# A change to a kernel

A Trainium2 kernel in Tile. Each change is traced through the code before it is run; then its result is given, and at the end why.

## The inputs

From the reference program:

~~~python
D_MODEL = 1024
BATCH = 1
SEQ = 512
DEPTH = 2
BLOCK = 128
HEAD_DIM = 64
N_HEADS_FOX = 16
N_HEADS_DIL = 16
WIDTH_FOX = N_HEADS_FOX * HEAD_DIM
WIDTH_DIL = N_HEADS_DIL * HEAD_DIM
DIL_PATTERNS = ((128, 1), (512, 4), (2048, 16))
N_HEADS_RET = 4
RET_QK_DIM = 256
RET_V_DIM = 512
RET_CHUNK = 128
ROT_BASE = 10000.0
EPS = 1e-6
NEG = -1e30
N_EVEN = (DEPTH + 1) // 2
N_ODD = DEPTH // 2
EVEN_IN = 4 * WIDTH_FOX + N_HEADS_FOX + 4 * WIDTH_DIL
EVEN_MIX = WIDTH_FOX + WIDTH_DIL
ODD_IN = 2 * N_HEADS_RET * RET_QK_DIM + 2 * N_HEADS_RET * RET_V_DIM
ODD_MIX = N_HEADS_RET * RET_V_DIM
kernel_name = "hybrid_fox_dilated_retention_trunk"
f32 = jnp.float32
_drawn_inputs = setup_inputs
def setup_inputs(seed: int = 0) -> dict:
    key = jax.random.key(seed)
    ks = jax.random.split(key, 12)
    x = jax.random.normal(ks[0], (BATCH, SEQ, D_MODEL), f32)
    even_norm = 1.0 + 0.02 * jax.random.normal(ks[1], (N_EVEN, D_MODEL), f32)
    even_w_in = jax.random.normal(ks[2], (N_EVEN, D_MODEL, EVEN_IN), f32) * D_MODEL ** -0.5
    even_b_f = jax.random.uniform(ks[3], (N_EVEN, N_HEADS_FOX), f32, 1.0, 5.0)
    even_w_out = jax.random.normal(ks[4], (N_EVEN, EVEN_MIX, D_MODEL), f32) * EVEN_MIX ** -0.5
    odd_norm = 1.0 + 0.02 * jax.random.normal(ks[5], (N_ODD, D_MODEL), f32)
    odd_w_in = jax.random.normal(ks[6], (N_ODD, D_MODEL, ODD_IN), f32) * D_MODEL ** -0.5
    odd_w_out = jax.random.normal(ks[7], (N_ODD, ODD_MIX, D_MODEL), f32) * ODD_MIX ** -0.5
    final_norm = 1.0 + 0.02 * jax.random.normal(ks[8], (D_MODEL,), f32)
    return {"x": x, "even_norm": even_norm, "even_w_in": even_w_in, "even_b_f": even_b_f,
            "even_w_out": even_w_out, "odd_norm": odd_norm, "odd_w_in": odd_w_in,
            "odd_w_out": odd_w_out, "final_norm": final_norm}
def setup_inputs(seed=0):
    import zlib
    import numpy as np
    out = dict(_drawn_inputs(seed))
    spreads = {}
    factors = {'even_norm': 6.559,
     'final_norm': 8.992,
     'odd_norm': 8.0,
     'odd_w_in': 2.768,
     'odd_w_out': 2.772}
    for name, (base, spread) in spreads.items():
        noise = np.random.default_rng([zlib.crc32(name.encode()), seed]).standard_normal(out[name].shape)
        drawn = base * np.exp(spread * noise) if base else spread * noise
        out[name] = __import__('jax').numpy.asarray(drawn.astype(out[name].dtype))
    for name, factor in factors.items():
        out[name] = (out[name] * factor).astype(out[name].dtype)
    return out
~~~

## The kernel

This version passes the check below.

~~~python
from contextlib import ExitStack
import numpy as np
import concourse.bass as bass
from concourse import mybir
from concourse._compat import with_exitstack
F32 = mybir.dt.float32
F32R = mybir.dt.float32r
AF = mybir.ActivationFunctionType
ALU = mybir.AluOpType
PSUM = bass.MemoryType.PSUM
P = 128
S = 512
D = 1024
KT = D // P
NT = S // P
EPS = 1e-6
WCH = 1088
WARM = 5
ORDER = "DFFFFDDD"
OUTS = {1: (0,), 2: (1,), 3: (2,), 4: (3,), 5: (4,), 7: (5,)}
MASKED = 1e30
OFF = (0, 128, 384, 768)
OFFT = (0, 512, 896, 1152)
TRI = 1280
def _tables():
    p = np.arange(P)[:, None]
    g = np.arange(S)[None, :]
    ident = np.eye(P, dtype=np.float32)
    d = p - g + 384
    mult = ((d >= 0) & (d <= 128)).astype(np.int64)
    mult += (d >= 0) & (d % 4 == 0)
    mult += (d >= 0) & (d % 16 == 0)
    dil = np.where(mult > 0, -np.log(np.maximum(mult, 1).astype(np.float64)), MASKED).astype(np.float32)
    causal = np.where(np.arange(P)[None, :] <= p, 0.0, MASKED).astype(np.float32)
    half = 128
    inv = (np.float32(1.0) / (np.float32(10000.0) ** np.linspace(0.0, 1.0, half, dtype=np.float32))).astype(np.float32)
    ang = (np.arange(S, dtype=np.float32)[None, :] * inv[:, None]).astype(np.float32)
    rot = np.stack([np.cos(ang.astype(np.float64)), np.sin(ang.astype(np.float64))], axis=1).astype(np.float32)
    lg = np.log1p(-np.power(np.float32(2.0), np.float32(-5.0) - np.arange(4, dtype=np.float32))).astype(np.float32)
    rel = (g - p).astype(np.float64)
    dec = np.where(rel[:, None, :] >= 0,
                   np.exp(lg.astype(np.float64)[None, :, None] * np.maximum(rel, 0.0)[:, None, :]),
                   0.0) / 16.0
    return {"ident": ident, "dil": dil, "causal": causal, "rot": rot, "dec": dec.astype(np.float32)}
@with_exitstack
def trunk(ctx: ExitStack, tc, x, even_norm, even_w_in, even_b_f, even_w_out,
          odd_norm, odd_w_in, odd_w_out, final_norm, ident_d, dil_d, causal_d, rot_d, dec_d, out):
    nc = tc.nc
    pe, act, dve, pool = nc.tensor, nc.scalar, nc.vector, nc.gpsimd
    dma = nc.sync.dma_start
    keep = ctx.enter_context(tc.tile_pool(name="keep", bufs=1))
    wp = ctx.enter_context(tc.tile_pool(name="wp", bufs=3))
    sm = ctx.enter_context(tc.tile_pool(name="sm", bufs=4))
    sm.tile([P, 96], F32, tag="pad", name="pad_sm", bufs=1)
    pp = ctx.enter_context(tc.tile_pool(name="pp", bufs=3, space=PSUM))
    ps_s = ctx.enter_context(tc.tile_pool(name="ps_s", bufs=2, space=PSUM))
    ps_t = ctx.enter_context(tc.tile_pool(name="ps_t", bufs=2, space=PSUM))
    ps_o = ctx.enter_context(tc.tile_pool(name="ps_o", bufs=1, space=PSUM))
    def r32(ap):
        return ap.bitcast(F32)
    keep.tile([P, 32], F32, name="pad_keep")
    xres = keep.tile([P, NT, D], F32, name="xres")
    xT = keep.tile([P, 2, KT, S], F32R, name="xT")
    xsrc = x[0].rearrange("(t p) d -> p t d", p=P)
    ident = keep.tile([P, P], F32, name="ident")
    grow = wp.tile([1, WCH], F32, tag="wl", name="grow")[:, 0:D]
    dma(out=grow, in_=even_norm[0].rearrange("(o d) -> o d", o=1))
    dma(out=xres[:, 0, :], in_=xsrc[:, 0, :])
    dma(out=ident, in_=ident_d)
    small = keep.tile([P, 64], F32, name="small")
    one = small[:, 0:1]
    gain1 = small[:, 8:8 + KT]
    pool.memset(one, 1.0)
    act.activation(one, one, AF.Sqrt)
    eps = small[:, 1:2]
    pool.memset(eps, EPS)
    def norm_gain(g_row, pool_, tag):
        g = pool_.tile([P, D], F32, tag=tag, name="gain")
        dma(out=g, in_=g_row.partition_broadcast(P))
        return g
    def rstd_of(v):
        sd = sm.tile([P, 1], F32, tag="sd", name="sd")
        act.activation(sd, v, AF.Sqrt)
        r = sm.tile([P, 1], F32, tag="rs", name="rs")
        dve.reciprocal(r, sd)
        e = sm.tile([P, 1], F32, tag="re", name="re")
        dve.scalar_tensor_tensor(e, r, v, r, ALU.mult, ALU.mult)
        dve.tensor_scalar(e, e, -0.5, 1.5, ALU.mult, ALU.add)
        dve.tensor_tensor(r, r, e, ALU.mult)
        return r
    def row_scale(t, junk):
        ss = sm.tile([P, 1], F32, tag="ss", name="ss")
        act.activation(junk, xres[:, t, :], AF.Square, accum_out=ss)
        v = sm.tile([P, 1], F32, tag="var", name="var")
        dve.tensor_scalar(v, ss, 1.0 / D, EPS, ALU.mult, ALU.add)
        return rstd_of(v)
    H = D // 2
    def half_stats(st, t, c, junk):
        ss = sm.tile([P, 1], F32, tag="ss", name="ss")
        act.activation(junk, xres[:, t, c * H:(c + 1) * H], AF.Square, accum_out=ss)
        v = sm.tile([P, 1], F32, tag="var", name="var")
        dve.tensor_scalar(v, ss, 1.0 / D, st["v"] if c else EPS, ALU.mult, ALU.add)
        st["v"] = v
        if c:
            st["r"] = rstd_of(v)
    def rms(t, gain, dst):
        dve.scalar_tensor_tensor(dst, xres[:, t, :], row_scale(t, dst), gain, ALU.mult, ALU.mult)
    def split(hi, lo, src, scale=1.0):
        act.activation(hi, src, AF.Copy, scale=scale)
        if isinstance(scale, float) and scale == 1.0:
            dve.tensor_tensor(lo, src, r32(hi), ALU.subtract)
        else:
            dve.scalar_tensor_tensor(lo, src, scale, r32(hi), ALU.mult, ALU.subtract)
    def transpose_tile(t, xn):
        for q in range(2):
            ps = ps_t.tile([P, 4, P], F32, tag="t", name="ps_xt")
            for k in range(4):
                kt = 4 * q + k
                pe.transpose(ps[:, k, :], xn[:, kt * P:(kt + 1) * P], ident)
            dst = xT[:, :, 4 * q:4 * q + 4, t * P:(t + 1) * P]
            split(dst[:, 0], dst[:, 1], ps)
    plan, loaded, ready, late = [], [], [], {}
    count = dict(split=0, used=0)
    def load_next():
        if plan:
            src, *how = plan.pop(0)
            raw = wp.tile([P, src.shape[0] // P, src.shape[1]], F32, tag="raw", name="w_raw")
            dma(out=raw, in_=src.rearrange("(k p) c -> p k c", p=P))
            loaded.append((raw, *how))
    def split_next():
        if loaded:
            raw, de, tiles, kt0 = loaded.pop(0)
            shape = list(raw.shape)
            if tiles:
                h, l = tiles(shape)
            else:
                n, at = (16, 0) if de == "f" else (0, 8 if de == "v" else 0)
                h, l = (wp.tile([P, WCH], F32R, tag=tag, name=name)[:, at:at + 1024 + n * shape[1]].rearrange(
                    "p (k c) -> p k c", k=shape[1]) for tag, name in (("wh", "w_h"), ("wl", "w_l")))
            src, h_, l_ = raw, h, l
            if de == "f":
                fw = late["fw"].pop(0)
                split(h[:, :, 256:], l[:, :, 256:], fw)
                h_, l_ = h[:, :, 0:256], l[:, :, 0:256]
            elif de is True:
                src = raw.rearrange("p k (f two) -> p k two f", two=2)
                h_, l_ = (z.rearrange("p k (two f) -> p k two f", two=2) for z in (h, l))
            if kt0 is not None:
                for k in range(shape[1]):
                    split(h_[:, k], l_[:, k], src[:, k], scale=gain1[:, kt0 + k:kt0 + k + 1])
            else:
                n = shape[1] // 2
                for i in range(2):
                    sl = slice(i * n, (i + 1) * n)
                    split(h_[:, sl], l_[:, sl], src[:, sl])
            ready.append((h, l))
            count["split"] += 1
        load_next()
    def weights():
        if len(ready) < 3:
            split_next()
        count["used"] += 1
        return ready.pop(0)
    MM = 0.216
    def three(ps, ah, al, bh, bl, first, last):
        pe.matmul(ps, lhsT=ah, rhs=bh, start=first, stop=False)
        pe.matmul(ps, lhsT=ah, rhs=bl, start=False, stop=False)
        pe.matmul(ps, lhsT=al, rhs=bh, start=False, stop=last)
    def proj_features(w, c0, done, deinterleave=False, gain=False):
        chunks = [(w[kc * 512:(kc + 1) * 512, c0:c0 + 256], deinterleave, None, 4 * kc if gain else None)
                  for kc in range(2)]
        def work():
            ps = [pp.tile([P, S], F32, tag="p", name=f"pf{b}") for b in range(2)]
            for kc in range(2):
                h, l = weights()
                for b in range(2):
                    for k in range(4):
                        kt = kc * 4 + k
                        cs = slice(b * P, (b + 1) * P)
                        three(ps[b], h[:, k, cs], l[:, k, cs], xT[:, 0, kt, :], xT[:, 1, kt, :],
                              kt == 0, kt == KT - 1)
                        if kt == KT - 1:
                            done(b, ps[b])
                        yield 3 * MM
        return chunks, work(), 48 * MM
    def proj_tokens(w, c0, done, by_tile=False, gain=False):
        chunks = [(w[kc * 512:(kc + 1) * 512, c0:c0 + 256], "v", None, 4 * kc if gain else None)
                  for kc in range(2)]
        def work():
            ps = [pp.tile([P, 2, 256], F32, tag="p", name=f"pt{b}") for b in range(2)]
            ws = [weights() for _ in range(2)] if by_tile else []
            for o in range(NT if by_tile else 2):
                if not by_tile:
                    ws.append(weights())
                for i in range(2 if by_tile else NT):
                    t, kc = (o, i) if by_tile else (i, o)
                    h, l = ws[kc]
                    for k in range(4):
                        kt = kc * 4 + k
                        ts_ = slice(t * P, (t + 1) * P)
                        three(ps[t // 2][:, t % 2, :], xT[:, 0, kt, ts_], xT[:, 1, kt, ts_], h[:, k, :], l[:, k, :],
                              kt == 0 and t % 2 == 0, kt == KT - 1 and t % 2 == 1)
                        if kt == KT - 1 and t % 2 == 1:
                            done(t // 2, ps[t // 2])
                        yield 1.5 * MM
        return chunks, work(), 48 * MM
    def fourth(shape):
        return [late["wpool"].tile(shape, F32R, tag=f"w{n}", name=f"w_{n}") for n in "hl"]
    def proj_more(w, c0, done):
        chunks = [(w[kc * 512:(kc + 1) * 512, c0:c0 + 256], "f", None, None) for kc in range(2)]
        def work():
            ws = [weights() for _ in range(2)]
            for t in range(NT):
                ps = pp.tile([P, S], F32, tag="p", name="pm")[:, 0:272]
                ts_ = slice(t * P, (t + 1) * P)
                for kt in range(KT):
                    h, l = ws[kt // 4]
                    three(ps, xT[:, 0, kt, ts_], xT[:, 1, kt, ts_], h[:, kt % 4, :], l[:, kt % 4, :],
                          kt == 0, kt == KT - 1)
                    if kt == KT - 1:
                        done(t, ps)
                    yield 1.6 * MM
        return chunks, work(), 51 * MM
    def proj_wide(w, c0, done):
        chunks = [(w[kc * 256:(kc + 1) * 256, c0:c0 + 512], False, fourth if kc == 3 else None, 2 * kc)
                  for kc in range(4)]
        def work():
            first, ws = count["used"], []
            for o in range(2):
                ps = [pp.tile([P, S], F32, tag="p", name="pw") for _ in range(2)]
                for kc in range(4):
                    if o == 0:
                        if count["split"] < first + 4:
                            split_next()
                        count["used"] += 1
                        ws.append(ready.pop(0))
                    h, l = ws[kc]
                    for i in range(2):
                        t = 2 * o + i
                        ts_ = slice(t * P, (t + 1) * P)
                        for k in range(2):
                            kt = 2 * kc + k
                            three(ps[i], xT[:, 0, kt, ts_], xT[:, 1, kt, ts_], h[:, k, :], l[:, k, :],
                                  kt == 0, kt == KT - 1)
                            if kt == KT - 1:
                                done(t, ps[i])
                            yield 3 * MM
                    if o and (kc < 3 or (loaded and loaded[0][2])):
                        split_next()
        return chunks, work(), 96 * MM
    def out_proj(y, w, rows, by_tile=None, homes={}, halves=False):
        nc_, nk = len(rows), 2 * len(rows)
        chunks = [(w[r:r + 256, cq * 512:(cq + 1) * 512], False, homes.get(nc_ * cq + i), None)
                  for cq in range(2) for i, r in enumerate(rows)]
        def one(t, cq, ws, c0=0, n=512):
            ps = pp.tile([P, 512], F32, tag="p", name="po")[:, 0:n]
            for k in range(nk):
                h, l = ws[k // 2]
                yh, yl = y(k // 2)
                ts_ = slice(t * P, (t + 1) * P)
                three(ps, yh[:, k % 2, ts_], yl[:, k % 2, ts_], h[:, k % 2, c0:c0 + n], l[:, k % 2, c0:c0 + n],
                      k == 0, k == nk - 1)
                if k == nk - 1:
                    at = cq * 512 + c0
                    xr = xres[:, t, at:at + n]
                    dve.tensor_tensor(xr, ps, xr, ALU.add)
                    if by_tile:
                        by_tile(t, at, at + n)
                yield 3 * MM * n / 512
        def work():
            if by_tile is None:
                for cq in range(2):
                    ws = [weights() for _ in range(nc_)]
                    for t in range(NT):
                        yield from one(t, cq, ws)
            else:
                ws = [[weights() for _ in range(nc_)] for cq in range(2)]
                for t in range(NT):
                    for cq in range(2):
                        if halves and (t, cq) == (NT - 1, 1):
                            yield from one(t, cq, ws[cq], 0, 256)
                            yield from one(t, cq, ws[cq], 256, 256)
                        else:
                            yield from one(t, cq, ws[cq])
        return chunks, work(), 24 * nk * MM
    def interleave(steps, fillers, upto=None):
        total = sum(f[2] for f in fillers)
        spent, n = 0.0, len(steps)
        flow = (c for f in fillers for c in f[1])
        for i, step in enumerate(steps):
            step()
            share = upto[i] if upto else (i + 1) / n
            while spent < total * share - 0.3:
                c = next(flow, None)
                if c is None:
                    break
                spent += c
        for _ in flow:
            pass
    win, win1 = even_w_in[0], odd_w_in[0]
    R = []
    for hd in range(4):
        r = dict(hd=hd)
        qk = [proj_features(win1, c0 + 256 * hd, lambda b, ps, r=r, n=n: late["rotate"](r, n)(b, ps), True, True)
              for n, c0 in (("k", 1024), ("q", 0))]
        v, g = ([proj_wide(win1, c0 + 512 * hd, lambda t, ps, r=r, n=n: late[n](r, t, ps))]
                for n, c0 in (("v", 2048), ("g", 4096)))
        if hd == 0:
            v = [proj_tokens(win1, 2048 + 256 * c, lambda b, ps, r=r, c=c: late["v0"](r, c)(b, ps), by_tile=c == 0,
                             gain=True)
                 for c in range(2)]
        r["proj"] = v + qk + g if hd == 0 else qk + g + v
        r["out"] = out_proj(lambda i, r=r: [z[:, 2 * i:2 * i + 2] for z in r["y"]], odd_w_out[0],
                            [512 * hd, 512 * hd + 256],
                            by_tile=(lambda t, a, b: late["final"](t, a, b)) if hd == 3 else None,
                            homes={3: fourth} if hd == 3 else {}, halves=hd == 3)
        R.append(r)
    fillers1 = R[0]["proj"] + [f for n in range(4) for f in (([R[n - 1]["out"]] if n else [])
                                                             + (R[n + 1]["proj"] if n < 3 else []))] + [R[3]["out"]]
    plan1 = [c for f in fillers1 for c in f[0]]
    with ExitStack() as l0:
        cst = l0.enter_context(tc.tile_pool(name="cst0", bufs=1))
        qp = l0.enter_context(tc.tile_pool(name="qp", bufs=5))
        gp = l0.enter_context(tc.tile_pool(name="gp", bufs=2))
        ap_ = l0.enter_context(tc.tile_pool(name="ap", bufs=4))
        cst.tile([P, 48], F32, name="pad_cst")
        dil = cst.tile([P, S], F32, name="dil")
        causal = cst.tile([P, P], F32, name="causal")
        bf = cst.tile([P, 16], F32, name="bf")
        fw = cst.tile([P, KT, 16], F32, name="fw")
        late["fw"] = [fw[:, 0:4], fw[:, 4:8]]
        def load_constants():
            dma(out=dil, in_=dil_d)
            dma(out=causal, in_=causal_d)
            dma(out=bf, in_=even_b_f[0].partition_broadcast(P))
            dma(out=fw, in_=win[:, 4096:4112].rearrange("(k p) c -> p k c", p=P))
            dma(out=gain1, in_=odd_norm[0].rearrange("(k p) -> p k", p=P))
        c_th = cst.tile([P, NT, 16], F32, name="c_th")
        c_dram = l0.enter_context(tc.tile_pool(name="cdram", bufs=1, space=bass.MemoryType.DRAM)).tile(
            [16, S], F32, name="c_dram")
        fg = {}
        def forget_z(t, ps):
            if t == 0:
                fg["t"] = ap_.tile([P, 8, NT * 16], F32, tag="bias", name="fg", bufs=3)
            dve.tensor_tensor(fg["t"][:, 0, t * 16:(t + 1) * 16], ps, bf, ALU.add)
        def forget_gates():
            place = dict(f_z=0, f_nz=1, f_mz=2, f_na=3, f_e=4, f_den=5, f_rec=6, f_s=7, f_s2=0, f_pol=1, f_lf=3)
            def tl(n):
                return fg["t"][:, place[n], :]
            zz = tl("f_z")
            nz = tl("f_nz")
            dve.tensor_scalar(nz, zz, -1.0, None, ALU.mult)
            mz = tl("f_mz")
            dve.tensor_scalar(mz, zz, 0.0, None, ALU.min)
            na = tl("f_na")
            dve.tensor_tensor(na, zz, nz, ALU.min)
            e = tl("f_e")
            act.activation(e, na, AF.Exp)
            den = tl("f_den")
            dve.tensor_scalar(den, e, 2.0, None, ALU.add)
            rec = tl("f_rec")
            dve.reciprocal(rec, den)
            s = tl("f_s")
            dve.tensor_tensor(s, e, rec, ALU.mult)
            s2 = tl("f_s2")
            dve.tensor_tensor(s2, s, s, ALU.mult)
            pol = tl("f_pol")
            dve.tensor_scalar(pol, s2, 1.0 / 21.0, None, ALU.mult)
            for n in (19, 17, 15, 13, 11, 9, 7, 5, 3):
                dve.scalar_tensor_tensor(pol, pol, 1.0 / n, s2, ALU.add, ALU.mult)
            dve.scalar_tensor_tensor(pol, pol, 1.0, s, ALU.add, ALU.mult)
            lf = tl("f_lf")
            dve.scalar_tensor_tensor(lf, pol, -2.0, mz, ALU.mult, ALU.add)
            fg["lf"] = lf
        def forget_sums():
            lf = fg["lf"]
            c_hs = ap_.tile([16, S], F32, tag="bias", name="c_hs", bufs=3)
            lt = ps_t.tile([16, S], F32, tag="t", name="ps_lt")
            for t in range(NT):
                pe.transpose(lt[:, t * P:(t + 1) * P], lf[:, t * 16:(t + 1) * 16], ident)
            lfs = ap_.tile([16, S], F32, tag="bias", name="lfs", bufs=3)
            dve.tensor_copy(lfs, lt)
            zero = ap_.tile([16, S], F32, tag="cs", name="zero16", bufs=2)
            pool.memset(zero, 0.0)
            dve.tensor_tensor_scan(c_hs, lfs, zero, 0.0, ALU.add, ALU.add)
            dma(out=c_dram, in_=c_hs)
            fg["c"] = c_hs
        def forget_turn():
            c_hs = fg["c"]
            ct = ps_t.tile([P, NT, 16], F32, tag="t", name="ps_ct")
            for t in range(NT):
                pe.transpose(ct[:, t, :], c_hs[:, t * P:(t + 1) * P], ident[0:16, 0:16])
            dve.tensor_scalar(c_th, ct, -1.0, None, ALU.mult)
        def evac_k(store):
            def done(b, ps):
                ka = qp.tile([P, S], F32R, tag="k", name="ka", bufs=6)
                kb = qp.tile([P, S], F32R, tag="k", name="kb", bufs=6)
                for k, own, other in ((ka, slice(0, 64), slice(64, 128)), (kb, slice(64, 128), slice(0, 64))):
                    act.activation(k[own, :], ps[own, :], AF.Copy)
                    dve.tensor_tensor(k[other, :], ps[own, :], r32(k[own, :]), ALU.subtract)
                store.extend([ka, kb])
            return done
        def evac_q(store):
            def done(b, ps):
                qa = qp.tile([P, 2, S], F32R, tag="q", name="qa")
                qb = qp.tile([P, 2, S], F32R, tag="q", name="qb")
                split(qa[:, 0, :], qa[:, 1, :], ps, scale=-0.125)
                dma(out=r32(qb[64:128, :, :]), in_=r32(qa[64:128, :, :]))
                dma(out=r32(qb[0:64, 0, :]), in_=r32(qa[64:128, 1, :]))
                dma(out=r32(qb[0:64, 1, :]), in_=r32(qa[64:128, 0, :]))
                dma(out=r32(qa[64:128, 0, :]), in_=r32(qa[0:64, 1, :]))
                dma(out=r32(qa[64:128, 1, :]), in_=r32(qa[0:64, 0, :]))
                store.extend([qa, qb])
            return done
        def evac_v(store):
            def done(b, ps):
                if b == 0:
                    store.append(gp.tile([P, NT, 4, P], F32R, tag="v", name="v"))
                vv = store[0][:, 2 * b:2 * b + 2].rearrange("p t (h e) (c d) -> p (t h) (e c) d", e=2, c=2)
                split(vv[:, :, 0::3], vv[:, :, 1:3], ps.rearrange("p t (h e d) -> p (t h) e d", e=2, d=64))
            return done
        def evac_more(store):
            def done(t, ps):
                if t == 0:
                    store.append(gp.tile([P, NT, 4, P], F32R, tag="v", name="v"))
                vv = store[0][:, t].rearrange("p (h e) (c d) -> p h (e c) d", e=2, c=2)
                split(vv[:, :, 0::3], vv[:, :, 1:3], ps[:, 0:256].rearrange("p (h e d) -> p h e d", e=2, d=64))
                forget_z(t, ps[:, 256:272])
                if t == NT - 1:
                    forget_gates()
            return done
        def evac_gate(store):
            def done(b, ps):
                if b == 0:
                    store.append(gp.tile([P, 2, S], F32, tag="gate", name="gate"))
                dve.tensor_copy(store[0][:, b, :], ps)
                if b == 1:
                    act.activation(store[0], store[0], AF.Silu)
            return done
        def softmax_block(hs, i):
            n = P * (i + 1)
            q, k = hs["q"], hs["k"]
            ps = ps_s.tile([P, S], F32, tag="s", name="ps_s")
            qs = slice(i * P, (i + 1) * P)
            pe.matmul(ps[:, 0:n], lhsT=q[:, 0, qs], rhs=k[:, 0:n], start=True, stop=False)
            pe.matmul(ps[:, 0:n], lhsT=q[:, 1, qs], rhs=k[:, 0:n], start=False, stop=True)
            st = sm.tile([P, 3], F32, tag="st", name="st", bufs=8)
            pi = ap_.tile([P, n], F32, tag=f"p{i}", name="pi", bufs=2)
            dve.tensor_tensor_reduce(pi[:, 0:n], ps[:, 0:n], hs["bias"](i), 1.0, 3e38, ALU.add, ALU.min,
                                     st[:, 0:1])
            act.activation(pi[:, 0:n], pi[:, 0:n], AF.Exp, bias=st[:, 0:1], scale=-1.0, accum_out=st[:, 1:2])
            dve.reciprocal(st[:, 2:3], st[:, 1:2])
            pool.tensor_scalar(pi[:, 0:n], pi[:, 0:n], st[:, 2:3], 1.0, ALU.mult, ALU.mult)
            hs["p"][i] = pi
        def transpose_block(hs, j):
            n = S - P * j
            pt = ps_t.tile([P, S], F32, tag="t", name="ps_pt")
            for i in range(j, NT):
                pe.transpose(pt[:, (i - j) * P:(i - j + 1) * P], hs["p"][i][:, j * P:(j + 1) * P], ident)
            th = ap_.tile([P, n], F32R, tag=f"pth{j}", name="pth", bufs=1)
            tl = ap_.tile([P, n], F32R, tag=f"ptl{j}", name="ptl", bufs=1)
            split(th[:, 0:n], tl[:, 0:n], pt[:, 0:n])
            hs["pt"][j] = th, tl
        def pv_block(hs, j):
            n = S - P * j
            if j == 0:
                hs["o"] = ps_o.tile([P, S], F32, tag="o", name="ps_o")
            po, v = hs["o"], hs["v"][:, j, hs["hd"], :]
            th, tl = hs["pt"][j]
            pe.matmul(po[:, j * P:S], lhsT=v, rhs=th[:, 0:n], start=(j == 0), stop=False)
            pe.matmul(po[:, j * P:S], lhsT=v, rhs=tl[:, 0:n], start=False, stop=(j == NT - 1))
        def finish_head(hs):
            g, (pair, e), po = hs["g"], divmod(hs["hd"], 2), hs["o"]
            if e == 0:
                g["y"] = ap_.tile([P, S], F32, tag="y", name="y", bufs=1)
                g["tmp"] = ap_.tile([P, S], F32, tag="tmp", name="tmp", bufs=1)
                if pair == 0:
                    g["yh"] = gp.tile([P, 2, S], F32R, tag="yh", name="yh", bufs=3)
                    g["yl"] = gp.tile([P, 2, S], F32R, tag="yl", name="yl", bufs=3)
            y, tmp = g["y"], g["tmp"]
            stay, move = (slice(0, 64), slice(64, 128)) if e == 0 else (slice(64, 128), slice(0, 64))
            act.activation(tmp[stay, :], po[move, :], AF.Copy)
            dve.tensor_tensor(y[stay, :], po[stay, :], tmp[stay, :], ALU.add)
            if e == 1:
                pool.tensor_tensor(y, y, g["gate"][0][:, pair, :], ALU.mult)
                split(g["yh"][:, pair, :], g["yl"][:, pair, :], y)
        def fox_bias(head):
            made = {}
            def make(i):
                if "cs" not in made:
                    made["cs"] = ap_.tile([P, S], F32, tag="cs", name="cs", bufs=2)
                    dma(out=made["cs"], in_=c_dram[head, :].partition_broadcast(P))
                n = P * (i + 1)
                row = ap_.tile([P, S], F32, tag="bias", name="bias", bufs=3)
                pool.tensor_scalar(row[:, 0:n], made["cs"][:, 0:n], 1.0, c_th[:, i, head:head + 1],
                                   ALU.mult, ALU.add)
                pool.tensor_tensor(row[:, n - P:n], row[:, n - P:n], causal, ALU.add)
                made[i] = row[:, 0:n]
            return make, made.__getitem__
        def dil_bias(head):
            return (lambda i: None), (lambda i: dil[:, 384 - P * i:S])
        G = []
        for kind in ORDER:
            j = sum(g["kind"] == kind for g in G)
            if kind == "D":
                base, bias, h0, r0 = [4112 + 1024 * i + 256 * j for i in range(4)], dil_bias, 0, 1024 + 256 * j
            else:
                base, bias, h0, r0 = [1024 * i + 256 * j for i in range(4)], fox_bias, 4 * j, 256 * j
            g = dict(kind=kind, q=[], k=[], v=[], gate=[], r0=r0, heads=[])
            cq, ck, cv, cg = base
            with_f = kind == "F" and j == 0
            g["proj"] = [proj_more(win, cv, evac_more(g["v"])) if with_f else
                         proj_tokens(win, cv, evac_v(g["v"]), by_tile=not G),
                         proj_features(win, ck, evac_k(g["k"])), proj_features(win, cq, evac_q(g["q"]))]
            g["gproj"] = proj_features(win, cg, evac_gate(g["gate"]))
            for hd in range(4):
                make, get = bias(h0 + hd)
                g["heads"].append(dict(g=g, hd=hd, make=make, bias=get, p={}, pt={}))
            G.append(g)
        heads = [h for g in G for h in g["heads"]]
        def at(f, calls):
            def work():
                for i, c in enumerate(f[1]):
                    if i in calls:
                        calls[i]()
                    yield c
            return f[0], work(), f[2]
        def last_tile(t, a, b):
            c = a // H
            half_stats(late, t, c, ap_.tile([P, H], F32, tag="cs", name="junk", bufs=2))
            if c:
                xn = qp.tile([P, D], F32, tag="q", name="xn")
                for h in range(2):
                    hs = slice(h * H, (h + 1) * H)
                    act.activation(xn[:, hs], xres[:, t, hs], AF.Copy, scale=late["r"])
                transpose_tile(t, xn)
        def in_q(shape):
            return [qp.tile(shape, F32R, tag="q", name=f"w_{n}") for n in "hl"]
        def in_y(shape):
            return [gp.tile(shape, F32R, tag=f"y{n}", name=f"w_{n}", bufs=3) for n in "hl"]
        def in_v(shape):
            hl = gp.tile([P, 2] + shape[1:], F32R, tag="v", name="w_hl")
            return hl[:, 0], hl[:, 1]
        def out_of(*js, **how):
            return out_proj(lambda i: (G[js[i]]["yh"], G[js[i]]["yl"]), even_w_out[0], [G[j]["r0"] for j in js], **how)
        def ahead(n):
            for _ in range(n):
                split_next()
            yield 0.0
        outs = {n: out_of(*js) for n, js in OUTS.items()}
        last_out = out_of(6, 7, by_tile=last_tile, homes={1: in_q, 2: in_y, 3: in_v})
        order = []
        for n in range(8):
            f = []
            nxt = G[n + 1]["proj"] if n < 7 else []
            if n == ORDER.index("F") - 1:
                nxt = nxt[:1] + [at(nxt[1], {14: forget_sums}), at(nxt[2], {5: forget_turn})]
            f.append(G[n]["gproj"])
            f += nxt[:1]
            f += [outs[n]] if n in outs else []
            f += nxt[1:] if n < 7 else [([], ahead(2), 0.0)]
            order.append(f)
        for f in G[0]["proj"] + [f for fs in order for f in fs] + [last_out]:
            plan.extend(f[0])
        plan.extend(plan1)
        def step(hn, k):
            def go():
                ahead = 4 * hn + k + 2
                if ahead < 4 * len(heads):
                    heads[ahead // 4]["make"](3 - ahead % 4)
                if hn < len(heads):
                    hs = heads[hn]
                    hs["q"], hs["k"] = hs["g"]["q"][hs["hd"]], hs["g"]["k"][hs["hd"]]
                    hs["v"] = hs["g"]["v"][0]
                    softmax_block(hs, 3 - k)
                if 0 <= hn - 1 < len(heads):
                    transpose_block(heads[hn - 1], k)
                    if k:
                        pv_block(heads[hn - 1], k - 1)
                if k == 0 and hn >= 2:
                    pv_block(heads[hn - 2], 3)
                    finish_head(heads[hn - 2])
            return go
        warm = pp.tile([P, P], F32, tag="p", name="warm")
        def warm_up(n, a):
            for _ in range(n):
                pe.matmul(warm, lhsT=ident, rhs=a, start=True, stop=True)
        xn = [qp.tile([P, D], F32, tag="q", name="xn") for _ in range(NT)]
        dma(out=xres[:, 1, :], in_=xsrc[:, 1, :])
        load_next()
        def load_rest():
            act.activation(xres[:, 2, 0:1], xres[:, 0, 0:1], AF.Copy)
            dma(out=xres[:, 2, :], in_=xsrc[:, 2, :])
            load_next()
            act.activation(xres[:, 3, 0:1], xres[:, 0, 0:1], AF.Copy)
            dma(out=xres[:, 3, :], in_=xsrc[:, 3, :])
        ones = ap_.tile([1, P], F32, tag="tmp", name="ones", bufs=1)
        pool.memset(ones, 1.0)
        gain0 = [ps_s.tile([P, S], F32, tag="s", name="gain0") for _ in range(2)]
        for h in range(2):
            pe.matmul(gain0[h], lhsT=ones, rhs=grow[:, h * S:(h + 1) * S], start=True, stop=True)
        warm_up(WARM, ident)
        with tc.manual_schedule(engines={mybir.EngineType.Activation, mybir.EngineType.DVE}):
            def stats(t, eng):
                ss, v, sd, r, e = (sm.tile([P, 1], F32, tag=n, name=n) for n in ("ss", "var", "sd", "rs", "re"))
                act.activation(xn[t], xres[:, t, :], AF.Square, accum_out=ss)
                act.activation(sd, ss, AF.Sqrt, bias=eps, scale=1.0 / D)
                if t == 0:
                    load_rest()
                eng.tensor_scalar(v, ss, 1.0 / D, EPS, ALU.mult, ALU.add)
                dve.reciprocal(r, sd)
                eng.tensor_tensor(e, r, v, ALU.mult)
                eng.tensor_tensor(e, e, r, ALU.mult)
                eng.tensor_scalar(e, e, -0.5, 1.5, ALU.mult, ALU.add)
                eng.tensor_tensor(r, r, e, ALU.mult)
                return r
            def norm(t, r):
                for h in range(2):
                    hs = slice(h * H, (h + 1) * H)
                    dve.scalar_tensor_tensor(xn[t][:, hs], xres[:, t, hs], r, gain0[h], ALU.mult, ALU.mult)
            norm(0, stats(0, dve))
            r = stats(1, pool)
            split_next()
            for t in range(NT):
                transpose_tile(t, xn[t])
                if t == 0:
                    warm_up(8, xn[0][:, 0:P])
                if t + 1 < NT:
                    norm(t + 1, r)
                if t == 0:
                    split_next()
                if t < 2:
                    r = stats(t + 2, pool)
        load_constants()
        for f in G[0]["proj"]:
            for _ in f[1]:
                pass
        for n in range(8):
            steps = [step(hn, k) for hn in range(4 * n, 4 * n + 4) for k in range(4)]
            if n == 7:
                steps += [step(32, k) for k in range(4)] + [step(33, 0)]
            interleave(steps, order[n])
        for _ in last_out[1]:
            pass
    with ExitStack() as l1:
        cst = l1.enter_context(tc.tile_pool(name="cst1", bufs=1))
        hp = l1.enter_context(tc.tile_pool(name="hp", bufs=1))
        ap1 = l1.enter_context(tc.tile_pool(name="ap1", bufs=2))
        rot = cst.tile([P, 2, S], F32, name="rot")
        dma(out=rot, in_=rot_d)
        cos, sin = rot[:, 0, :], rot[:, 1, :]
        dec = cst.tile([P, 4, S], F32, name="dec")
        dma(out=dec, in_=dec_d)
        def rotate_done(r, which):
            def done(b, ps):
                if b == 0:
                    r["t"] = [ap1.tile([P, S], F32, tag=f"rt{i}", name=f"rt{i}", bufs=1) for i in range(4)]
                    dve.tensor_tensor(r["t"][0], ps, cos, ALU.mult)
                    dve.tensor_tensor(r["t"][2], ps, sin, ALU.mult)
                    return
                t = r["t"]
                hi = hp.tile([P, 2, S], F32R, tag=which + "h", name=which + "h")
                lo = hp.tile([P, 2, S], F32R, tag=which + "l", name=which + "l")
                dve.tensor_tensor(t[1], ps, sin, ALU.mult)
                dve.tensor_tensor(t[3], ps, cos, ALU.mult)
                pool.tensor_tensor(t[0], t[0], t[1], ALU.subtract)
                pool.tensor_tensor(t[2], t[2], t[3], ALU.add)
                split(hi[:, 0, :], lo[:, 0, :], t[0])
                split(hi[:, 1, :], lo[:, 1, :], t[2])
                r[which] = hi, lo
            return done
        def v0_done(r, c):
            def done(b, ps):
                if b == 0 and c == 0:
                    r["v"] = (hp.tile([P, NT, S], F32R, tag="vh", name="vh"),
                              hp.tile([P, NT, S], F32R, tag="vl", name="vl"))
                cs = slice(256 * c, 256 * (c + 1))
                split(r["v"][0][:, 2 * b:2 * b + 2, cs], r["v"][1][:, 2 * b:2 * b + 2, cs], ps)
            return done
        def v_done(r, t, ps):
            if t == 0:
                r["v"] = (hp.tile([P, NT, S], F32R, tag="vh", name="vh"),
                          hp.tile([P, NT, S], F32R, tag="vl", name="vl"))
            split(r["v"][0][:, t, :], r["v"][1][:, t, :], ps)
        def g_done(r, t, ps):
            if t == 0:
                r["g"] = hp.tile([P, NT, S], F32, tag="gate1", name="gate1", bufs=2)
            dve.tensor_copy(r["g"][:, t, :], ps)
            if t == NT - 1:
                act.activation(r["g"], r["g"], AF.Silu)
        def scores(r, j):
            n = S - P * j
            (kh, kl), (qh, ql) = r["k"], r["q"]
            if j == 0:
                r["a"] = (hp.tile([P, TRI], F32R, tag="ah", name="ah"), hp.tile([P, TRI], F32R, tag="al", name="al"))
            ps = ps_s.tile([P, S], F32, tag="s", name="ps_a")
            for e in range(2):
                three(ps[:, 0:n], kh[:, e, j * P:(j + 1) * P], kl[:, e, j * P:(j + 1) * P],
                      qh[:, e, j * P:S], ql[:, e, j * P:S], e == 0, e == 1)
            a = ap1.tile([P, S], F32, tag="a", name="a")
            dve.tensor_tensor(a[:, 0:n], ps[:, 0:n], dec[:, r["hd"], 0:n], ALU.mult)
            split(r["a"][0][:, OFFT[j]:OFFT[j] + n], r["a"][1][:, OFFT[j]:OFFT[j] + n], a[:, 0:n])
        def retain(r, i):
            (ah, al), (vh, vl) = r["a"], r["v"]
            po = ps_s.tile([P, S], F32, tag="s", name="ps_r") if i % 2 else ps_o.tile([P, S], F32, tag="o", name="ps_r")
            for j in range(i + 1):
                c = OFFT[j] + (i - j) * P
                three(po, ah[:, c:c + P], al[:, c:c + P], vh[:, j, :], vl[:, j, :], j == 0, j == i)
            stt = sm.tile([P, 6], F32, tag="bn", name="bn")
            dve.bn_stats(stt, po)
            mv = sm.tile([P, 2], F32, tag="mv", name="mv")
            dve.bn_aggr(mv, stt)
            yn = ap1.tile([P, S], F32, tag="yn", name="yn")
            dve.scalar_tensor_tensor(yn, po, mv[:, 0:1], r["g"][:, i, :], ALU.subtract, ALU.mult)
            v = sm.tile([P, 1], F32, tag="var", name="var1")
            dve.tensor_scalar(v, mv[:, 1:2], EPS, None, ALU.add)
            act.activation(yn, yn, AF.Copy, scale=rstd_of(v))
            r["yn", i] = yn
        def y_block(r, i):
            if i == 0:
                r["y"] = (hp.tile([P, 4, S], F32R, tag="y1h", name="y1h"), hp.tile([P, 4, S], F32R, tag="y1l", name="y1l"))
            pt = ps_t.tile([P, 4, P], F32, tag="t", name="ps_yt")
            for k in range(4):
                pe.transpose(pt[:, k, :], r["yn", i][:, k * P:(k + 1) * P], ident)
            split(r["y"][0][:, :, i * P:(i + 1) * P], r["y"][1][:, :, i * P:(i + 1) * P], pt)
        def steps_of(r, f):
            return [lambda fn=fn, i=i: fn(r, i) for fn, i in f]
        UPTO = (.06, .12, .18, .24, .30, .36, .42, .48, .55, .62, .68, .74)
        SCORES = [(scores, j) for j in range(NT)]
        REST = [(retain, 0), (retain, 1), (y_block, 0), (retain, 2), (y_block, 1), (retain, 3), (y_block, 2), (y_block, 3)]
        late.update(wpool=l1.enter_context(tc.tile_pool(name="wlast", bufs=1)), rotate=rotate_done,
                    v0=v0_done, v=v_done, g=g_done)
        for f in R[0]["proj"]:
            for _ in f[1]:
                pass
        dst = out[0].rearrange("(t p) d -> p t d", p=P)
        def final(t, a, b):
            gain = late["gain"]
            if a == 0:
                late["o"] = wp.tile([P, D], F32, tag="raw", name="o")
                late["xg"] = ap1.tile([P, H], F32, tag="a", name="xg")
                late["v"] = EPS
            o, xg, v = late["o"], late["xg"], late["v"]
            ss = sm.tile([P, 1], F32, tag="ss", name="ss")
            act.activation(o[:, a:b], xres[:, t, a:b], AF.Square, accum_out=ss)
            if b == D:
                sd, r = (sm.tile([P, 1], F32, tag=n, name=n) for n in ("sd", "rs"))
                act.activation(sd, ss, AF.Sqrt, bias=v, scale=1.0 / D)
            late["v"] = sm.tile([P, 1], F32, tag="var", name="var")
            dve.tensor_scalar(late["v"], ss, 1.0 / D, v, ALU.mult, ALU.add)
            if a == 0:
                pool.tensor_tensor(xg, xres[:, t, 0:H], gain[:, 0:H], ALU.mult)
            if b < D:
                return
            dve.reciprocal(r, sd)
            e = sm.tile([P, 1], F32, tag="re", name="re")
            dve.scalar_tensor_tensor(e, r, late["v"], r, ALU.mult, ALU.mult)
            dve.scalar_tensor_tensor(r, e, 3.0, r, ALU.subtract, ALU.mult)
            act.activation(o[:, 0:H], xg, AF.Copy, scale=r)
            dve.scalar_tensor_tensor(o[:, H:D], xres[:, t, H:D], r, gain[:, H:D], ALU.mult, ALU.mult)
            for h in range(2):
                dma(out=dst[:, t, h * H:(h + 1) * H], in_=o[:, h * H:(h + 1) * H])
        late["gain"] = norm_gain(final_norm, hp, "gain")
        act.activation(late["gain"], late["gain"], AF.Copy, scale=-0.5)
        late["final"] = final
        for n in range(3):
            fill = ([R[n - 1]["out"]] if n else []) + R[n + 1]["proj"]
            interleave(steps_of(R[n], SCORES + REST), fill, UPTO)
        tiles = R[3]["out"][1]
        def out_tile(r, t):
            for _ in range(8):
                next(tiles)
        interleave(steps_of(R[3], SCORES + [(retain, i) for i in range(NT)]), [R[2]["out"]])
        for fn in steps_of(R[3], [(y_block, 0), (y_block, 1), (out_tile, 0), (y_block, 2), (out_tile, 1), (y_block, 3)]):
            fn()
        for _ in tiles:
            pass
_INS = ['x', 'even_norm', 'even_w_in', 'even_b_f', 'even_w_out', 'odd_norm', 'odd_w_in', 'odd_w_out', 'final_norm']
_OUTS = [((1, 512, 1024), 'float32')]
def kernel(**inputs):
    import numpy as _np
    import concourse.bacc as _bacc
    import concourse.tile as _tile
    from concourse import mybir as _mybir
    from concourse.bass_utils import run_bass_kernel_spmd as _run
    nc = _bacc.Bacc("TRN2", target_bir_lowering=False, num_devices=1)
    arrays, args = {}, []
    named = [(name, _np.ascontiguousarray(inputs[name])) for name in _INS] + list(_tables().items())
    for name, a in named:
        arrays[f"in_{name}_dram"] = a
        args.append(nc.dram_tensor(f"in_{name}_dram", a.shape, _mybir.dt.from_np(a.dtype), kind="ExternalInput").ap())
    for i, (shape, dtype) in enumerate(_OUTS):
        dt = _mybir.dt.from_np(_np.dtype(dtype))
        args.append(nc.dram_tensor(f"out_{i}_dram", shape, dt, kind="ExternalOutput").ap())
    with _tile.TileContext(nc) as tc:
        with tc.manual_schedule(engines={_mybir.EngineType.Pool}):
            trunk(tc, *args)
    r = _run(nc, [arrays], core_ids=[0])
    got = tuple(r.results[0][f"out_{i}_dram"] for i in range(len(_OUTS)))
    return got[0]
~~~

## The check

Each version is built for the chip and then run in the instruction-level simulator with its race detector on. The run must end, and the outputs must be finite and agree with the reference within bounds. A version can fail by a data race, a semaphore race, a deadlock, NaN or inf, wrong values, a read of memory that it has not written, or a refusal by the build. The simulator fills memory that was never written with NaN and refuses most reads of bytes that still belong to an earlier tile. Tile gives a tile its slot at its first write; tiles of one tag take their slots in the order in which the code first writes them, while other ready work may be reordered; a deadlock over slots is found when the kernel is built. The race detector takes semaphore waits and drains, with what follows from them, as order. Queue order serves between TensorE's matmuls and transposes, except in the row-tile case below; on another engine it does not order a compute instruction's write after an earlier compute instruction's read, whatever the distance. It also counts as data races, when nothing orders them, two engines on one PSUM bank and 32-partition quadrant, reads included; two matmuls from different row tiles of one tiling mode into one bank and quadrant; and two Pool instructions in which different Q7 cores both read or both write the same 16 partitions, the cores being counted from each operand's start partition. A wait on an engine's compute instruction covers its earlier compute instructions. Most reads of SBUF or PSUM bytes last written under another tensor's name are refused, padding included.

## Change 1, to the kernel above

~~~diff
--- before.py
+++ after.py
@@ -555,9 +555,10 @@
             nxt = G[n + 1]["proj"] if n < 7 else []
             if n == ORDER.index("F") - 1:
                 nxt = nxt[:1] + [at(nxt[1], {14: forget_sums}), at(nxt[2], {5: forget_turn})]
+            f += [outs[n]] if n in outs and n < 7 else []
             f.append(G[n]["gproj"])
             f += nxt[:1]
-            f += [outs[n]] if n in outs else []
+            f += [outs[n]] if n == 7 else []
             f += nxt[1:] if n < 7 else [([], ahead(2), 0.0)]
             order.append(f)
         for f in G[0]["proj"] + [f for fs in order for f in fs] + [last_out]:
~~~

### Trace

1. The diff has two edits, both in the list `f` built for each group `n`.
 - Added: `f += [outs[n]] if n in outs and n < 7 else []`, ahead of `f.append(G[n]["gproj"])`. It touches the position of `outs[1]` to `outs[5]`, hence the issue point of their matmuls (PSUM tag "p", weight tags "wh"/"wl"/"raw", reads of `yh`/`yl`, updates of `xres`).
 - Replaced: the old place now holds `f += [outs[n]] if n == 7 else []`. `outs[7]` keeps its position.
 No shape, tile or semaphore is named.

2. Do weights still reach the right consumer? `plan` is extended from `for f in G[0]["proj"] + [f for fs in order for f in fs] + [last_out]`, and `interleave` consumes `order[n]` in the same order. Loads, splits and `ready.pop(0)` move together. `outs[1]` has two chunks (`cq` 0 and 1), one `weights()` each, both `[256, 512]`, and the tiles are [P,2,512] under "wh"/"wl", 1024 of 1088 columns. A three-deep ready list sees the same FIFO in a new sequence, so pairing holds.

3. Do the `at` calls shift? `forget_sums` and `forget_turn` are attached for n == 0 only, since `ORDER.index("F") - 1` is 0, and 0 is not in OUTS. `order[0]` is unchanged.

4. When is the input of `outs[n]` written? OUTS maps n to group n-1 for n = 1..5. `out_proj` has `nk = 2` and reads `yh[:, k % 2, ts_]` and `yl[:, k % 2, ts_]`, so k = 1 reads pair 1. Pair 1 is written only in `finish_head` with e == 1, pair 1, that is hd == 3: `split(g["yh"][:, pair, :], g["yl"][:, pair, :], y)`. `finish_head(heads[hn - 2])` runs at `k == 0`. For group 0, head 3 needs hn = 5, k = 0. Iteration n = 1 has hn = 4..7, so hn = 5, k = 0 is step index 4 of 16.

5. Which writes exist by step 0 of n = 1? Head 0 (hn = 2) creates `yh` and `yl`; head 1 (hn = 3) writes pair 0; head 2 (hn = 4, k = 0, step 0 itself) writes only `y` and `tmp` on half the partitions. So `G[0]["yh"]` exists with pair 0 filled, and no KeyError arises. Pair 1 has no writer yet.

6. How far does the filler get after step 0? Total for n = 1: out_proj 24·2·0.216 = 10.368, gproj 10.368, three projections of group 2 at 10.368 each, together 51.84. The share is 1/16, so the loop runs while spent < 3.24 - 0.3 = 2.94. Each out_proj piece costs 0.648, so five pieces run: spent 0.648, 1.296, 1.944, 2.592, 3.24.
 Piece 1 is t = 0, k = 0, reading pair 0, which is written. Piece 2 is t = 0, k = 1: `three(ps, yh[:, 1, 0:128], yl[:, 1, 0:128], ...)`. That reads pair 1 four steps before its first write is issued.

7. Could Tile put the write first? Dependencies come from program order: at the read no writer of pair 1 is recorded, so the later `split` becomes a write after a read and is made to wait for the matmul. The read cannot get behind the write. No cycle follows: the matmul waits only on weights, pair 0 and its PSUM slot, and the later write waits on the matmul.

8. What lies in those bytes? `yh` and `yl` come from `gp`, tag "yh"/"yl", bufs=3, and group 0's tiles are the first under those tags. `gp` is opened inside `l0` on top of pools that stay open, so no earlier tile used that space. Both tiles have their slot from the pair 0 write, but their second 512 columns have never been written. They hold the simulator's NaN fill, not an older tile.

9. In the old order, gproj (10.368) and the first projection of group 2 (10.368) came first: 20.736 of filler. After step index 3 the budget is 12.96 - 0.3 = 12.66 with about one piece of overshoot, so `outs[1]` was not begun before head 3 was finished at index 4. The old position supplied that order; nothing else in the code does.

10. The other moved calls repeat the shape: in n = 2..5, pair 1 of group n-1 also waits for step index 4 while the filler reads it after step 0. `outs[7]` reads group 5, long finished. Unread pair 1 would also spoil `xres` rows through `dve.tensor_tensor(xr, ps, xr, ALU.add)`.

11. Weighing: the read of `yh[:, 1, 0:128]` before any write is certain on every schedule and is the earliest fault met. It is a read of never-written memory, with NaN in the residual as its continuation. No race, deadlock or build refusal comes before it on the printed lines. The forecast is a refused or unwritten read.

Verdict before the run: it reads memory that it has not written, or goes out of bounds (chance of passing: 2 in 100).

### Result

The version read memory that it had not written, or went out of bounds.

~~~text
RuntimeError: Attempt to read data for sbuf tensor yh_895 (id: 121) accessed memory that's uninitialized
~~~

## Trying a fix

Steps 4 to 8 found it: `yh_895` is the `yh` tile of a finished group's predecessor slot in `OUTS`, group n-1, whose pair 1 waits for step index 4. A repair that keeps the new position can supply finished inputs at step 0 of every early iteration; delaying each projection by one group does so.

~~~diff
--- before.py
+++ after.py
@@ -18,5 +18,5 @@
 WARM = 5
 ORDER = "DFFFFDDD"
-OUTS = {1: (0,), 2: (1,), 3: (2,), 4: (3,), 5: (4,), 7: (5,)}
+OUTS = {2: (0,), 3: (1,), 4: (2,), 5: (3,), 6: (4,), 7: (5,)}
 MASKED = 1e30
 OFF = (0, 128, 384, 768)
~~~

Group n-2 finishes at step index 4 of iteration n-1, before `outs[n]` starts. Three `yh`/`yl` buffers suffice: group n takes group n-3's slot at index 12, after `outs[n-1]`. Iteration 1 shrinks to 41.472, like iteration 6 before: at index 3 its budget is 10.068, inside gproj, so the next `v` write still follows the last read of its slot. Weight order and residual order stay paired. The remaining risk is an unforeseen slot cycle. Chance of passing: 92 in 100.

The patched version passed the check.

The run confirms that the printed order passes; it was not run on a chip. The patch cures the fault and keeps `outs[n]` ahead of `gproj`. Its price is that the output projections of groups 0 to 4 each run one iteration later, and so start later than in the kernel before change 1: iteration 1 loses that filler and iteration 6 gains it. The cause's "a finished group's predecessor slot" is wrong: group n-1 is unfinished at step 0, and `OUTS` holds group numbers. That the named tile is group n-1's is likely.

## Why change 1 failed

The deciding rule, that unwritten bytes may as a rule not be read, is the simulator's, and the message states it; the order of read and write comes from the code. Before the change, 20.736 of filler stood ahead of `outs[1]`, so its first piece came only once step index 6 had run, behind head 3's `split`. A chip would be harmed: the matmul would multiply whatever the bytes hold and `dve.tensor_tensor(xr, ps, xr, ALU.add)` would add it to `xres`.

The trace in hindsight. Step 6 decided it; recounted, its numbers hold, as do 20.736 and 12.66 in step 9. Steps 4 and 5 place the writer correctly. One slip, in step 10: "Unread pair 1" is false, since pair 1 is read; it is unwritten. The failing run shows the read refused before any NaN is reported. The message does not name the group, so group 0 stays likely. The repeats in n = 2..5, named in step 10, were not reached in that run; the patched version does not have them, because each of those iterations now projects group n-2, which is finished at step index 4 of iteration n-1.

To carry over. When a filler is moved earlier in an interleaved schedule, compute which step index first issues each of its reads and compare that with the step that issues the last write of the tile, part by part. A dependency tracker that follows program order cannot mend a read issued before its writer.
